# A change to a kernel

A Trainium2 kernel in Tile. Each change is traced through the code before it is run; then its result is given, and at the end why.

## The inputs

From the reference program:

~~~python
D_MODEL = 1024
BATCH = 1
SEQ = 1024
DEPTH = 1
DEC_BATCH = 1
DEC_SEQ = 1024
PAST_LEN = 128
HEAD_DIM = 64
N_HEADS = 8
N_KV = 2
GROUP = N_HEADS // N_KV
ATT_WIDTH = N_HEADS * HEAD_DIM
KV_WIDTH = N_KV * HEAD_DIM
GM_HEADS = 8
GM_HD = 64
GM_WIDTH = GM_HEADS * GM_HD
MIX_WIDTH = ATT_WIDTH + GM_WIDTH
IN_WIDTH = ATT_WIDTH + 2 * KV_WIDTH + 2 * GM_WIDTH
BLK = 128
WINDOW = 128
CHUNK = 128
N_BUCKETS = 32
MAX_DIST = 128
D_FF = int(math.ceil(8 * D_MODEL / 3 / 256) * 256)
EPS = 1e-6
NEG = -1e30
kernel_name = "hymba_style_window_gqa_gmlp_encoder"
_drawn_inputs = setup_inputs
def setup_inputs(seed: int = 0) -> dict:
    key = jax.random.key(seed)
    ks = jax.random.split(key, 20)
    f = jnp.float32
    nrm = lambda k, shape, s: jax.random.normal(k, shape, f) * s
    L = DEPTH
    return {
        "x_prompt": nrm(ks[0], (BATCH, SEQ, D_MODEL), 1.0),
        "x_sample": nrm(ks[1], (DEC_BATCH, DEC_SEQ, D_MODEL), 1.0),
        "rel_bias_table": nrm(ks[2], (N_BUCKETS, N_HEADS), 0.5),
        "norm1": 1.0 + nrm(ks[3], (L, D_MODEL), 0.05),
        "w_in": nrm(ks[4], (L, D_MODEL, IN_WIDTH), D_MODEL ** -0.5),
        "q_gain": 1.0 + nrm(ks[5], (L, HEAD_DIM), 0.05),
        "k_gain": 1.0 + nrm(ks[6], (L, HEAD_DIM), 0.05),
        "sink": nrm(ks[7], (L, N_HEADS), 0.5),
        "v_gain": 1.0 + nrm(ks[8], (L, GM_WIDTH), 0.05),
        "w_s": nrm(ks[9], (L, GM_HEADS, CHUNK, CHUNK), CHUNK ** -0.5),
        "b_s": 1.0 + nrm(ks[10], (L, GM_HEADS, CHUNK), 0.1),
        "attn_out_gain": 1.0 + nrm(ks[11], (L, ATT_WIDTH), 0.05),
        "gmlp_out_gain": 1.0 + nrm(ks[12], (L, GM_WIDTH), 0.05),
        "w_o": nrm(ks[13], (L, MIX_WIDTH, D_MODEL), MIX_WIDTH ** -0.5),
        "norm2": 1.0 + nrm(ks[14], (L, D_MODEL), 0.05),
        "w_gate": nrm(ks[15], (L, D_MODEL, D_FF), D_MODEL ** -0.5),
        "w_up": nrm(ks[16], (L, D_MODEL, D_FF), D_MODEL ** -0.5),
        "w_down": nrm(ks[17], (L, D_FF, D_MODEL), D_FF ** -0.5),
    }
def setup_inputs(seed=0):
    import zlib
    import numpy as np
    out = dict(_drawn_inputs(seed))
    spreads = {}
    factors = {'sink': 64.0, 'v_gain': 3.129, 'b_s': 3.565}
    for name, (base, spread) in spreads.items():
        noise = np.random.default_rng([zlib.crc32(name.encode()), seed]).standard_normal(out[name].shape)
        drawn = base * np.exp(spread * noise) if base else spread * noise
        out[name] = __import__('jax').numpy.asarray(drawn.astype(out[name].dtype))
    for name, factor in factors.items():
        out[name] = (out[name] * factor).astype(out[name].dtype)
    return out
~~~

## The kernel

This version passes the check below. Parts that the changes do not touch are left out, as marked.

~~~python
import math
from contextlib import ExitStack
import concourse.bass as bass
import concourse.tile as tile
from concourse import mybir
from concourse.masks import make_identity
from concourse._compat import with_exitstack
F32 = mybir.dt.float32
F32R = mybir.dt.float32r
F16 = mybir.dt.float16
AF = mybir.ActivationFunctionType
ALU = mybir.AluOpType
AX = mybir.AxisListType
P = 128
D = 1024
KD = D // P
NT = 16
TS = 8
NH = 8
NKV = 2
HD = 64
AW = 512
GW = 512
NF = 22
EPS = 1e-6
NEG = -1e30
SINK_CLAMP = 80.0
SQRT_2_PI = math.sqrt(2.0 / math.pi)
GROUP = 4
NFILL = 3
PT_L = (0, 3)
PG = 1
MIX_UP = 256.0
WO2_AT = (7, 10, 11, 13)
WO_LD = (5, 7, 10, 11)
WO_AT = (6, 8, 11, 12)
WO_NORM = 16384.0
H_NORM = 256.0
W_NORM = 16384.0
QK_UP = 4.0
QK_SC = QK_UP * QK_UP * math.sqrt(HD)
A_NORM = 16384.0
AT = dict(
    loadx=-43.881, xhi=-33.043, xlo=-30.276, rsum=-29.644, rpow=-29.313, proj=-23.505, pstep=0.544, evac=0.058, qksum=-15.892,
    scale=-12.631, turnq=-12.312, hi=-10.517, lo=-7.619, sc=0.192, tr=3.624, trd=4.116, pv=2.327, ex=2.811,
    norm=6.71, norm2=11.259, finish=17.507, finish_pow=17.97, finish2=40.676, gmf=-26.818, gmstep=2.858, ld_gv=-5.686, st1=1.728,
    ld_gu=21.124, sp_gv=-2.88, sp_gu=25.516, gvstep=0.02, gustep=0.288, st2=11.369,
)
DT = dict(
    ms0=-8.0, ms1=-7.5, mx0=-13.949, mx1=-11.679, xr0=-11.199, xr1=-7.545, ta=-5.743, tb=-3.638, tc=1.886, nu=8.268, nt=8.797, h0=10.459,
    p0=13, h1=14.83, p1=15.401, raw0=45.957, raw1=54.748, prep=52.704, preps=0.249, tl=57.369, tls=0.412, tk=58.051,
    tks=0.597, ul=64.811, uls=0.974, uk=67.481, uks=0.956,
)
TW = {
# ... lines 55 to 79 left out
):
    nc = tc.nc
    cp = ctx.enter_context(tc.tile_pool(name="cp", bufs=1))
    sm = ctx.enter_context(tc.tile_pool(name="sm", bufs=4))
    big = ctx.enter_context(tc.tile_pool(name="big", bufs=4))
    k4p = ctx.enter_context(tc.tile_pool(name="k4p", bufs=1))
    psm = ctx.enter_context(tc.tile_pool(name="psm", bufs=4, space=bass.MemoryType.PSUM))
    psx = ctx.enter_context(tc.tile_pool(name="psx", bufs=4, space=bass.MemoryType.PSUM))
    dr = ctx.enter_context(tc.tile_pool(name="dr", bufs=1, space=bass.MemoryType.DRAM))
    slots = {"L": 12, "M": 8, "XL": 3, "XN": 3, "S": 9}
    def k4(tag, name, shape=(P, D), dt=F32):
        return k4p.tile(list(shape), dt, tag=tag, name=name, bufs=slots[tag])
    def h16(name, shape=(P, KD, 512), dt=F32R):
        return big.tile(list(shape), dt, tag="h16", name=name)
    def backwards(ap):
        parts, (step, n) = ap.ap
        return bass.AP(tensor=ap.tensor, offset=ap.offset + (n - 1) * step, ap=[list(parts), [-step, n]])
    def small(name, w, bufs=2, dt=F32):
        return sm.tile([P, w], dt, tag=f"s_{name}", name=name, bufs=bufs)
    def mm(name, shape):
        return psm.tile(list(shape), F32, tag="mm", name=name)
    def xx(name, shape):
        return psx.tile(list(shape), F32, tag="xx", name=name)
    def split(hi, lo, src):
        nc.scalar.copy(hi, src)
        nc.vector.tensor_sub(lo, src, hi.bitcast(F32))
    def split16(hi, lo, src):
        nc.scalar.copy(hi, src)
        nc.vector.tensor_sub(lo, src, hi)
    def split_gain(hi, lo, src, gain):
        nc.scalar.mul(hi, src, gain)
        nc.vector.scalar_tensor_tensor(lo, src, gain, hi.bitcast(F32), ALU.mult, ALU.subtract)
    def split_gain16(hi, lo, src, gain):
        nc.scalar.mul(hi, src, gain)
        nc.vector.scalar_tensor_tensor(lo, src, gain, hi, ALU.mult, ALU.subtract)
    load = nc.sync.dma_start
    store = nc.sync.dma_start
    ident = cp.tile([P, P], F32, name="ident")
    make_identity(nc, ident)
    nhalf = cp.tile([P, 16], F32, name="nhalf")
    nc.gpsimd.memset(nhalf, -0.5)
    pm = cp.tile([P, 2], F32, name="pm")
    nc.gpsimd.memset(pm[:, 0:1], -0.5)
    nc.gpsimd.memset(pm[:, 1:2], 0.5)
    onec = cp.tile([P, P], F32, name="onec")
    nc.gpsimd.memset(onec, 1.0)
    cst = cp.tile([P, 3 * KD + 2 * NH + 2], F32, name="cst")
    nc.sync.dma_start(cst, consts)
    g1s, gos, n2g = (cst[:, n * KD : (n + 1) * KD] for n in range(3))
    sks, bss = (cst[:, 3 * KD + n * NH : 3 * KD + (n + 1) * NH] for n in range(2))
    qks = cst[:, 3 * KD + 2 * NH : 3 * KD + 2 * NH + 2]
    n2s = cp.tile([P, KD], F32, name="n2s")
    qkc = cp.tile([P, 16], F32, name="qkc")
# ... lines 133 to 136 left out
    nc.tensor.matmul(ps_qk, onec, qk2, start=True, stop=True)
# ... lines 138 to 149 left out
    skc = cp.tile([P, NH], F32, name="skc")
    nc.vector.tensor_scalar(skc, sks, -1.0, SINK_CLAMP, ALU.mult, ALU.add)
    def rsqrt_mean(name, ms, w, eps, up=1.0):
        t = small(name + "_e", w)
        if up == 1.0:
            nc.vector.tensor_scalar_add(t, ms, eps)
        else:
            nc.vector.tensor_scalar(t, ms, eps, up**-2, ALU.add, ALU.mult)
        r = small(name + "_r", w)
        nc.gpsimd.tensor_tensor(r, t, nhalf[:, :w], ALU.pow)
        return r
    mix_a = [dr.tile([P, AW], F32, name=f"mix_a{t}") for t in range(NT)]
    mix_g = [dr.tile([P, GW], F32, name=f"mix_g{t}") for t in range(NT)]
    x1_d = [dr.tile([P, D], F32, name=f"x1_d{t}") for t in range(NT)]
    t_d = [[dr.tile([P, 4, 512], F32, name=f"t_d{s}_{i}") for i in range(7)] for s in range(2)]
    act_d = [dr.tile([P, NF // 2, 2, 512], F32, name=f"act_d{i}") for i in range(7)]
    row_d = dr.tile([NH, 512], F32, name="row_d")
    rstd_all = cp.tile([P, NT], F32, name="rstd_all")
    rstd1 = [rstd_all[:, t : t + 1] for t in range(NT)]
    w_in_v = w_in.rearrange("(k p) c -> p k c", p=P)
# ... lines 170 to 172 left out
    hT = {}
    xst = {}
    def load_x(t):
        st = k4("XL", f"xs{t}", (P, KD, P))
        load(st, xT[t])
        xst[t] = st
    def split_x_hi(t):
        hi = k4("S", f"xh{t}", (P, KD, P), F32R)
        nc.scalar.copy(hi, xst[t])
        xst[t] = (xst[t], hi)
    def split_x_lo(t, eng=nc.vector):
        st, hi = xst.pop(t)
        lo = k4("S", f"xl{t}", (P, KD, P), F32R)
        eng.tensor_sub(lo, st, hi.bitcast(F32))
        hT[t] = lambda k: (hi[:, k, :], lo[:, k, :])
    def split_x(t):
        load_x(t)
        split_x_hi(t)
        split_x_lo(t)
    xms = {}
    xns = {}
    def rstd1_load(t, tag="XN"):
        xns[t] = k4(tag, f"xn{t}")
        load(xns[t], xn[t])
    def rstd1_sum(t):
        if t not in xns:
            rstd1_load(t)
        xt = xns.pop(t)
        xms[t] = small("x_ms", 1)
        nc.scalar.activation(xt, xt, AF.Square, scale=1.0 / 32.0, accum_out=xms[t])
    def rstd1_pow(t):
        e = small("x_e", 1)
        nc.vector.tensor_scalar_add(e, xms.pop(t), EPS)
        nc.gpsimd.tensor_tensor(rstd1[t], e, nhalf[:, :1], ALU.pow)
    def mm3(ps, x, w_hi, w_lo, first, last):
        xh, xl = x
        nc.tensor.matmul(ps, xh, w_hi, start=first, stop=False)
        nc.tensor.matmul(ps, xh, w_lo, start=False, stop=False)
        nc.tensor.matmul(ps, xl, w_hi, start=False, stop=last)
    def load_wq(k):
        st = k4("XN", f"wq{k}", (P, AW))
        load(st, w_in_v[:, k, 0:AW])
        split_gain(wq_hi[:, k, :], wq_lo[:, k, :], st, g1s[:, k : k + 1])
    def load_wkv(k0):
        st = k4("XN", f"wkv{k0}", (P, 4, 256))
        load(st, w_in_v[:, k0 : k0 + 4, AW : AW + 256])
        for j in range(4):
            k = k0 + j
            split_gain(wkv[:, 0, k, :], wkv[:, 1, k, :], st[:, j, :], g1s[:, k : k + 1])
    tabs = cp.tile([NKV * 16 + 1, NH], F32, name="tabs")
# ... lines 223 to 225 left out
    for k in range(KD):
# ... lines 227 to 242 left out
        if k == 2:
            ps_row = xx("ps_row", [NH, 512])
            nc.tensor.matmul(ps_row, tabs, oh, start=True, stop=True)
            rows = k4("S", "rows", (NH, 512))
            nc.vector.tensor_scalar_mul(rows, ps_row, bias_sc[0:NH])
            nc.gpsimd.dma_start(row_d, rows)
    for t in range(GROUP):
        hT[t] = lambda k, t=t: (his[k // 2][:, k % 2, t, :], los[k // 2][:, k % 2, t, :])
    for k0 in (0, 4):
        load_wkv(k0)
    for t in range(GROUP):
        rstd1_load(t, "L")
    bias = h16("bias", (P, NH, 384), F32)
    load(bias, bass.AP(tensor=row_d.tensor, offset=row_d.offset + 1, ap=[[1, P], [512, NH], [1, 384]]))
    junk = k4("S", "junk", (P, KD, P))
    vss = cp.tile([P, 2], F32, name="vss")
    nc.gpsimd.memset(vss, 0.0)
    nc.scalar.activation(junk, wkv[:, 0, :, P:256].bitcast(F32), AF.Square, accum_out=vss[:, 0:1])
    ps_v = xx("ps_v", [P, 2])
    nc.tensor.matmul(ps_v, onec, vss, start=True, stop=True)
    vtot = cp.tile([P, 1], F32, name="vtot")
    nc.vector.tensor_scalar_add(vtot, ps_v[:, 0:1], 1e-37)
    sv = cp.tile([P, 1], F32, name="sv")
    epsv = cp.tile([P, 1], F32, name="epsv")
    nc.gpsimd.tensor_tensor(sv, vtot, nhalf[:, :1], ALU.pow)
    nc.vector.tensor_scalar_mul(sv, sv, 512.0)
    nc.vector.tensor_scalar_min(epsv, sv, 1e18)
    nc.vector.tensor_mul(epsv, epsv, epsv)
    nc.vector.tensor_scalar_mul(epsv, epsv, EPS * MIX_UP**-2)
    kT = {}
    vS = {}
    def seq_tiles(s):
        kT[s] = k4("L", f"k{s}", (P, 2, TS * P), F16)
        vS[s] = k4("L", f"v{s}", (P, TS, 2, P), F16)
    qT = {}
    live = {}
    def proj_pieces(t):
        if t < GROUP:
            pq = pq0[t]
        else:
            pq = mm(f"pq{t}", [P, AW])
            for k in range(KD):
                mm3(pq, hT[t](k), wq_hi[:, k, :], wq_lo[:, k, :], k == 0, k == KD - 1)
                yield
        r1 = rstd1[t]
        qk = k4("S", f"qk{t}")
        nc.scalar.mul(
            qk[:, 0:AW].rearrange("p (j v d) -> p v j d", v=NKV, d=HD),
            pq.rearrange("p (v j d) -> p v j d", v=NKV, d=HD),
            r1,
        )
        pkv = (xx if t < GROUP else mm)(f"pkv{t}", [P, 256])
        live[t] = [qk, pkv]
        rs = small("rs", 1)
        nc.vector.tensor_mul(rs, r1, sv)
        live[t].append(rs)
        for k in range(KD):
            mm3(pkv, hT[t](k), wkv[:, 0, k, :], wkv[:, 1, k, :], k == 0, k == KD - 1)
            if k % 2:
                yield
    def proj_evac(t):
        s, i = divmod(t, TS)
        qk, pkv, rs = live[t]
        nc.scalar.mul(
            qk[:, AW : AW + P], pkv[:, 0:P], rstd1[t]
        )
        nc.scalar.mul(vS[s][:, i, 0, :], pkv[:, P:256], rs)
        sq = k4("XN", f"sq{t}")
        live[t].append(sq)
        nc.scalar.activation(sq[:, 0:640], qk[:, 0:640], AF.Square)
    def qk_sum(t):
        s, i = divmod(t, TS)
        qk, pkv, rs, sq = live[t]
        nc.vector.scalar_tensor_tensor(
            vS[s][:, i, 1, :], pkv[:, P:256], rs, vS[s][:, i, 0, :], ALU.mult, ALU.subtract
        )
        ss = small("qk_ss", 10)
        nc.vector.tensor_reduce(ss, sq[:, 0:640].rearrange("p (h d) -> p h d", d=HD), AX.X, ALU.add)
        live[t] = (qk, rsqrt_mean("qk", ss, 10, EPS * HD, 8.0))
    def qk_scale(t):
        qk, rqk = live[t]
        qd = qk[:, 0:640].rearrange("p (h d) -> p h d", d=HD)
        nc.vector.tensor_tensor(qd, qd, rqk[:, :, None].to_broadcast([P, 10, HD]), ALU.mult)
    def qk_turn(t):
        qk = live[t][0]
        pk = mm(f"pk{t}", [P, P])
        nc.tensor.transpose(pk, qk[:, AW:640], ident)
        pt = mm(f"pt{t}", [P, NH // 2, P])
        for j in range(NH // 2):
            nc.tensor.transpose(pt[:, j, :], qk[:, j * P : (j + 1) * P], ident)
        live[t] = (pk, pt)
    def qk_hi(t):
        s, i = divmod(t, TS)
        pk, pt = live[t]
        nc.scalar.mul(kT[s][:, 0, i * P : (i + 1) * P], pk, kgn)
        qT[t] = k4("S", f"qt{t}", (P, 2, NH // 2, P), F16)
        nc.scalar.mul(qT[t][:, 0], pt, qgn)
    def qk_lo(t):
        s, i = divmod(t, TS)
        pk, pt = live.pop(t)
        ks = slice(i * P, (i + 1) * P)
        nc.vector.scalar_tensor_tensor(
            kT[s][:, 1, ks], pk, kgn, kT[s][:, 0, ks], ALU.mult, ALU.subtract
        )
        nc.vector.scalar_tensor_tensor(
            qT[t][:, 1], pt, qgn, qT[t][:, 0], ALU.mult, ALU.subtract
        )
    ra_all = cp.tile([P, NT], F32, name="ra_all")
    class Attn:
        def __init__(self, t):
            self.t = t
            self.s, self.i = divmod(t, TS)
            self.lo_b, hi_b = max(self.i - 1, 0), min(self.i + 1, TS - 1)
            self.nb = hi_b - self.lo_b + 1
            self.W = self.nb * P
            self.off = (self.lo_b - self.i + 1) * P
            self.mn = small("mx", NH)
            self.sums = small("sums", NH)
            self.prs, self.pTs, self.phs = {}, {}, {}
# ... lines 362 to 384 left out
        def exps(self, hp):
            W = self.W
            sc = self.prs[hp]
            for v in range(NKV):
# ... lines 389 to 396 left out
                )
        def norm(self):
            self.e = e = small("ab", NH)
            nc.vector.tensor_tensor(e, self.mn, skc, ALU.min)
            nc.vector.tensor_add(e, e, sks)
            nc.scalar.activation(e, e, AF.Exp)
        def norm2(self):
            self.f = small("f", NH)
            nc.vector.tensor_add(self.e, self.sums, self.e)
            nc.vector.reciprocal(self.f, self.e)
        def turn(self, hp):
            W = self.W
            sc = self.prs.pop(hp)
            ph = k4("M", f"ph{self.t}_{hp}", (P, 2, 2, W), F16)
            nc.scalar.copy(ph[:, 0], sc[:, :, :W])
            nc.vector.tensor_sub(ph[:, 1], sc[:, :, :W], ph[:, 0])
            self.phs[hp] = ph
        def turn_dma(self, hp):
            ph, W = self.phs.pop(hp), self.W
            pT = k4("L" if hp in PT_L else "M", f"pT{self.t}_{hp}", (P, 2, 2, W), F16)
            dst = pT.rearrange("p c j (b q) -> p (c j b) q", q=P)
            load(dst, ph.rearrange("p c j w -> p (c j w)"), transpose=True)
            for v in range(NKV):
                self.pTs[v * GROUP + hp] = pT[:, :, v]
        def pv(self, h):
            if h == 0:
                self.po = mm(f"po{self.t}", [P, NH, HD])
            pT = self.pTs.pop(h)
            v = h // 4
            for b in range(self.nb):
                vh = vS[self.s][:, self.lo_b + b, 0, v * HD : (v + 1) * HD]
                vl = vS[self.s][:, self.lo_b + b, 1, v * HD : (v + 1) * HD]
                bs = slice(b * P, (b + 1) * P)
                nc.tensor.matmul(self.po[:, h, :], pT[:, 0, bs], vh, start=b == 0, stop=False)
                nc.tensor.matmul(self.po[:, h, :], pT[:, 0, bs], vl, start=False, stop=False)
                nc.tensor.matmul(self.po[:, h, :], pT[:, 1, bs], vh, start=False, stop=b == self.nb - 1)
        def finish(self):
            self.o = o = k4("L", f"o{self.t}", (P, 2, AW))
            nc.vector.tensor_tensor(
                o[:, 0].rearrange("p (h d) -> p h d", h=NH),
                self.po,
                self.f[:, :, None].to_broadcast([P, NH, HD]),
                ALU.mult,
            )
            self.ms = small("a_ms", 1)
            nc.scalar.activation(o[:, 1], o[:, 0], AF.Square, scale=1.0 / math.sqrt(AW), accum_out=self.ms)
        def finish_pow(self):
            t = small("a_e", 1)
            nc.vector.scalar_tensor_tensor(t, self.ms, MIX_UP**-2, epsv, ALU.mult, ALU.add)
            nc.gpsimd.tensor_tensor(ra_all[:, self.t : self.t + 1], t, nhalf[:, :1], ALU.pow)
        def finish2(self):
            store(mix_a[self.t], self.o[:, 0])
    wgl = {}
    gst = {}
    def load_gw(nm_, j):
        c0 = {"gv": 1280, "gu": 768}[nm_]
        gst[nm_, j] = k4("XL", f"st{nm_}{j}", (P, 2, 512))
        load(gst[nm_, j], w_in_v[:, 2 * j : 2 * j + 2, c0 : c0 + 512])
    def split_gw(nm_, k):
        if k == 0:
            wgl[nm_] = (h16(f"w{nm_}_hi"), h16(f"w{nm_}_lo"))
        hi, lo = wgl[nm_]
        split_gain(hi[:, k, :], lo[:, k, :], gst[nm_, k // 2][:, k % 2, :], g1s[:, k : k + 1])
    pxg = {}
    def gm_pieces(t, z):
        nm_ = ("gv", "gu")[z]
        if z == 0:
            pxg[t] = k4("S", f"xg{t}", (P, 2, GW))
        ps = mm(f"p{nm_}{t}", [P, GW])
        for k in range(KD):
            mm3(ps, hT[t](k), wgl[nm_][0][:, k, :], wgl[nm_][1][:, k, :], k == 0, k == KD - 1)
            yield
        if z:
            c = t % GROUP
            dst = grp[t // GROUP][0][c // 2][:, c % 2, :] if c else pxg[t][:, 1]
            nc.scalar.activation(dst, ps, AF.Gelu_apprx_tanh, scale=rstd1[t])
        elif t < NFILL:
            nc.scalar.mul(pxg[t][:, 0], ps, rstd1[t])
        else:
            nc.scalar.activation(pxg[t][:, 0], ps, AF.Gelu_apprx_tanh, scale=rstd1[t])
        yield
    def run(it, n=None):
        while n is None or n > 0:
            if next(it, "end") == "end":
                return False
            if n is not None:
                n -= 1
        return True
    seq_tiles(0)
    for t in range(GROUP):
# ... lines 487 to 489 left out
    def at(time, fn, *args):
        events.append((time, len(events), fn, args))
    att = {}
    fills = {}
    def start_attn(t):
        att[t] = Attn(t)
    def fill(t, n):
        if t not in fills:
            fills[t] = proj_pieces(t) if t < NT else gm_pieces(t - NT, 0)
        run(fills[t], n)
    def xlo(t):
        split_x_lo(t % NT)
    for t in range(NT):
        T = 8.0 * t
        R, Q, A = (T + TW.get((c, t), 0.0) for c in "RQA")
        if t < GROUP:
            at(-20.0 + t, lambda t: run(proj_pieces(t)), t)
            at(-16.0 + t + AT["st1"], proj_evac, t)
            at(-16.0 + t + AT["st1"], qk_sum, t)
        if t < GROUP - 1:
            at(-14.5 + t + AT["st2"], qk_scale, t)
            at(-14.0 + t + AT["st2"], qk_turn, t)
            at(-13.9 + t + AT["st2"], qk_hi, t)
            at(-13.5 + t + AT["st2"], qk_lo, t)
        if t == TS - 4:
            at(T, seq_tiles, 1)
        if t == NT - 3:
            for nm_ in ("gv", "gu"):
                for k in range(KD):
                    if k % 2 == 0:
                        at(T + AT["ld_" + nm_] + k * AT[nm_ + "step"], load_gw, nm_, k // 2)
                    at(T + AT["sp_" + nm_] + k * AT[nm_ + "step"], split_gw, nm_, k)
        if t >= GROUP:
            at(R + AT["loadx"], load_x, t)
            at(R + AT["xhi"], split_x_hi, t)
            at(R + AT["xlo"], xlo, t)
            at(R + AT["rsum"], rstd1_sum, t)
            at(R + AT["rpow"], rstd1_pow, t)
            for k in range(0, 13, PG):
                at(R + AT["proj"] + k * AT["pstep"], fill, t, PG)
            at(R + AT["proj"] + 12 * AT["pstep"] + AT["evac"], proj_evac, t)
            at(Q + AT["qksum"], qk_sum, t)
        if t >= GROUP - 1:
            at(Q + AT["scale"], qk_scale, t)
            at(Q + AT["turnq"], qk_turn, t)
            at(Q + AT["hi"], qk_hi, t)
            at(Q + AT["lo"], qk_lo, t)
        at(A - 0.01, start_attn, t)
        for h in range(NH):
            if h % 2:
                at(A + 7.5 + h + AT["pv"], lambda t, h: [att[t].pv(v * GROUP + h // 2) for v in range(NKV)], t, h)
                at(A + h - 0.5 + AT["sc"], lambda t, h: att[t].scores(h // 2), t, h)
                at(A + h + AT["ex"], lambda t, h: att[t].exps(h // 2), t, h)
                at(A + h + AT["tr"], lambda t, h: att[t].turn(h // 2), t, h)
                at(A + h + AT["trd"], lambda t, h: att[t].turn_dma(h // 2), t, h)
        for nm_ in ("norm", "norm2", "finish", "finish_pow", "finish2"):
            at(A + AT[nm_], lambda t, nm_: getattr(att[t], nm_)(), t, nm_)
    for t in range(NT, NT + NFILL):
        T = 8.0 * t
        at(T + AT["xhi"], load_x, t - NT)
        at(T + AT["xhi"], split_x_hi, t - NT)
        at(T + AT["xlo"], xlo, t)
        for k in range(9):
            at(T + AT["gmf"] + k * AT["gmstep"], fill, t, 1)
    events.sort(key=lambda e: e[:2])
    E = mybir.EngineType
    with tc.manual_schedule(engines={E.Pool}):
        for _, _, fn, args in events:
            fn(*args)
    ws_hi = k4("L", "ws_hi", (P, NH, P), F32R)
    ws_lo = k4("L", "ws_lo", (P, NH, P), F32R)
    st = k4("XL", "ws_st", (P, NH, P))
    load(st, wsT)
    split(ws_hi, ws_lo, st)
    vgs = k4("XN", "vgs", (P, GW))
# ... lines 565 to 575 left out
        xg = pxg.pop(t)
# ... lines 577 to 588 left out
    def gm_group(gi):
        run(gm_group_pieces(gi))
    def gm_group_pieces(gi):
        us, vh, vl = grp[gi]
        for h in range(NH):
# ... lines 594 to 599 left out
            for c2 in range(2):
                u2 = us[c2][:, :, h * HD : (h + 1) * HD]
                nc.vector.scalar_tensor_tensor(
                    u2, ps[:, c2 * 2 : c2 * 2 + 2, :], bss[:, h : h + 1], u2, ALU.add, ALU.mult
                )
            yield
        for c in range(GROUP):
            t = gi * GROUP + c
            g = us[c // 2][:, c % 2, :]
            jk = k4("S", f"gj{t}", (P, GW))
            ms = small("x_ms", 1)
            nc.scalar.activation(jk, g, AF.Square, scale=1.0 / math.sqrt(GW), accum_out=ms)
            rg = rsqrt_mean("v", ms, 1, EPS, MIX_UP)
            nc.vector.tensor_scalar_mul(jk, g, rg)
            store(mix_g[t], jk)
    wo = {}
    wss = cp.tile([P, KD], F32, name="wss")
    wgain = cp.tile([P, KD], F32, name="wgain")
    winv = cp.tile([P, 1], F32, name="winv")
    def wo_sum(k):
        st = k4("XN", f"wss{k}")
        load(st, w_o[k * P : (k + 1) * P, :])
        nc.scalar.activation(st, st, AF.Square, scale=gos[:, k : k + 1], accum_out=wss[:, k : k + 1])
    def wo_gain():
        ps = xx("ps_w", [P, KD])
        nc.tensor.matmul(ps, onec, wss, start=True, stop=True)
        tot = small("m", 1)
        nc.vector.tensor_reduce(tot, ps, AX.X, ALU.add)
        nc.vector.tensor_scalar_add(tot, tot, 1e-37)
        r = small("den", 1)
        nc.gpsimd.tensor_tensor(r, tot, nhalf[:, :1], ALU.pow)
        nc.gpsimd.tensor_tensor(winv, tot, pm[:, 1:2], ALU.pow)
        nc.vector.tensor_scalar_mul(winv, winv, 1.0 / (WO_NORM * MIX_UP))
        nc.vector.tensor_scalar_mul(r, r, WO_NORM)
# ... lines 634 to 637 left out
    def wo_load(k):
        wraw[k] = [k4("XN", f"wr{j}", (P, 2, 512)) for j in (k, k + 4)]
        for r, j in zip(wraw[k], (k, k + 4)):
            load(r, w_o[j * P : (j + 1) * P, :].rearrange("p (z d) -> p z d", z=2))
    def wo_step(k):
        r0, r1 = wraw[k]
        for r, j in ((r0, k), (r1, k + 4)):
            tc.keep_in_program_order(nc.scalar.mul(r, r, wgain[:, j : j + 1]))
        b11, b12, b21, b22 = r0[:, 0], r0[:, 1], r1[:, 0], r1[:, 1]
        split16(wo[0][0][:, k, :], wo[0][1][:, k, :], b11)
        split16(wo[2][0][:, k, :], wo[2][1][:, k, :], b21)
        nc.vector.tensor_sub(b11, b12, b11)
        nc.vector.tensor_sub(b12, b22, b12)
        nc.vector.tensor_sub(b22, b22, b11)
        nc.vector.tensor_sub(b21, b21, b22)
    def wo_step2(k):
        r0, r1 = wraw.pop(k)
        b11, b12, b21, b22 = r0[:, 0], r0[:, 1], r1[:, 0], r1[:, 1]
        for i, src in ((1, b22), (3, b12), (4, b11), (5, b21)):
            split16(wo[i][0][:, k, :], wo[i][1][:, k, :], src)
    def wo_last():
        wo[6] = [k4("L", f"wo6{c}", (P, 4, 512), F16) for c in "hl"]
        for z in range(2):
            st = k4("XN", f"wq_{z}", (P, 2, 512))
            r0 = (4 + 2 * z) * P
            load(st, w_o[r0 : r0 + 2 * P, 512:D].rearrange("(k p) d -> p k d", p=P))
            for j in range(2):
                k = 2 * z + j
                split_gain16(wo[6][0][:, k, :], wo[6][1][:, k, :], st[:, j], wgain[:, 4 + k : 5 + k])
    h2 = {}
    st_b = {}
    EARLY = [(0, 0), (0, 1), (1, 0), (1, 1)]
    kss = cp.tile([P, 8], F32, name="kss")
    winvs, wsc = {}, {}
    def early_sum(i):
        p, m = EARLY[i // 2]
        st = k4("XL", f"es{i}")
        load(st, (wg, wu)[m][2 * p + i % 2].rearrange("p k c -> p (k c)"))
        nc.scalar.activation(st, st, AF.Square, accum_out=kss[:, i : i + 1])
    def early_scale():
        ps = xx("ps_es", [P, 4, 2])
        nc.tensor.matmul(ps, onec, kss, start=True, stop=True)
        er = cp.tile([P, 2, 4], F32, name="es_er")
        e, r = er[:, 0], er[:, 1]
        nc.vector.tensor_reduce(e, ps, AX.X, ALU.add)
        nc.vector.tensor_scalar(e, e, W_NORM**-2, 1e-37, ALU.mult, ALU.add)
        nc.gpsimd.tensor_tensor(r, e, nhalf[:, 0:4], ALU.pow)
        nc.vector.tensor_mul(e, e, r)
        nc.vector.tensor_scalar_mul(e, e, n2r[:, 1:2])
        for j, key in enumerate(EARLY):
            wsc[key], winvs[key] = r[:, j : j + 1], e[:, j : j + 1]
    pairs = [(s * TS + q, s * TS + q + 4) for s in range(2) for q in range(4)]
    mixes, xrs, pms = {}, {}, {}
    def mix_load(t):
        mixes[t] = k4("XL", f"mix{t}")
        load(mixes[t][:, 0:AW], mix_a[t])
        load(mixes[t][:, AW:D], mix_g[t])
    def mix_scale(t):
        nc.scalar.mul(mixes[t][:, 0:AW], mixes[t][:, 0:AW], ra_all[:, t : t + 1])
    def xr_load(t):
        xrs[t] = k4("XN", f"xr{t}")
        load(xrs[t], xn[t])
# ... lines 700 to 722 left out
    def turn_b(n):
        sc, ops, done = st_b[n]
        a11, a12, p21, a22 = pms.pop(n)
        a21, s1, s2, s3, s4 = (sc[:, i] for i in range(5))
        nc.vector.tensor_sub(s3, a11, a21)
        nc.vector.tensor_sub(s2, s1, a11)
        split16(*ops[1], s2)
        nc.vector.tensor_sub(s4, a12, s2)
        split16(*ops[3], s3)
        done.extend((1, 3))
    def turn_c(n):
        sc, ops, done = st_b[n]
        assert 1 in done
        split16(*ops[4], sc[:, 1])
        split16(*ops[6], sc[:, 4])
        done.extend((4, 6))
# ... lines 739 to 774 left out
            wo_step(WO_AT.index(t))
        if t in WO2_AT:
            wo_step2(WO2_AT.index(t))
        if t in WO_LD:
            wo_load(WO_LD.index(t))
    def norm_pair(name, total, mul, width=1):
        e = cp.tile([P, 2 * width], F32, name=name + "_e")
        r = cp.tile([P, 2 * width], F32, name=name + "_r")
        for j in range(2):
            nc.vector.tensor_scalar(e[:, j : j + 1], total, mul, 1e-37, ALU.mult, ALU.add)
        nc.gpsimd.tensor_tensor(r, e, pm, ALU.pow)
        return r
    n2ss = small("m", 1)
    n2j = small("sums", KD)
    nc.scalar.activation(n2j, n2g, AF.Square, accum_out=n2ss)
    ps_n2 = xx("ps_n2", [P, 1])
    nc.tensor.matmul(ps_n2, onec, n2ss, start=True, stop=True)
    n2r = norm_pair("n2", ps_n2, H_NORM**-2)
    nc.vector.tensor_scalar_mul(n2s, n2g, n2r[:, 0:1])
    early_scale()
    def o_product(ops, i, ps, first, last):
        for k in range(4):
            mh, ml = ops[i][0][:, k, :], ops[i][1][:, k, :]
            wh, wl = wo[i][0][:, k, :], wo[i][1][:, k, :]
            more = dict(skip_group_check=not first)
            nc.tensor.matmul(ps, mh, wh, start=first and k == 0, stop=False, **more)
            nc.tensor.matmul(ps, mh, wl, start=False, stop=False, **more)
            nc.tensor.matmul(ps, ml, wh, start=False, stop=last and k == 3, **more)
    def o_norm(t):
        xt = x1s.pop(t)
        store(x1_d[t], xt)
        xs = k4("L", f"xs{t}")
        ms = small("a_ms", 1)
        nc.scalar.activation(xs, xt, AF.Square, scale=1.0 / 32.0, accum_out=ms)
        r2 = rsqrt_mean("a", ms, 1, EPS)
        nc.scalar.mul(xs, xt, r2)
        st_b["x", t] = xs
    def o_pair(n):
        def product(i, ps, first, last):
            tick(7 * n + i)
            assert i in st_b[n][2]
            o_product(st_b[n][1], i, ps, first, last)
# ... lines 817 to 820 left out
        def done(x, z, src):
            sl = slice(z * 512, (z + 1) * 512)
            nc.vector.scalar_tensor_tensor(x[:, sl], src, winv, x[:, sl], ALU.mult, ALU.add)
# ... lines 824 to 851 left out
    def o_h2(t):
        xs = st_b.pop(("x", t))
        hf = k4("L", f"hf{t}", (P, KD, P))
        for z in range(2):
            pt = xx(f"ph{t}_{z}", [P, 4, P])
            for j in range(4):
                k = z * 4 + j
                nc.tensor.transpose(pt[:, j, :], xs[:, k * P : (k + 1) * P], ident)
            for j in range(4):
                k = z * 4 + j
                nc.scalar.mul(hf[:, k, :], pt[:, j, :], n2s[:, k : k + 1])
        h2s[t] = hf
# ... lines 864 to 869 left out
        def put(op, src):
            if s == 0 and op < 4:
                if op % 2 == 0 and (s, op) not in tops:
                    top_pair(s, op)
                hi, lo = tops[s, op]
                split16(hi[:, :, cs], lo[:, :, cs], src)
            else:
                store(t_d[s][op][:, :, cs], src)
# ... lines 878 to 895 left out
    traw = {}
    def top_load(s, i, z, tag="XL"):
        traw[s, i, z] = k4(tag, f"tr{s}_{i}_{z}", (P, 2, 512))
        assert s == 0 or len(puts) == NT
        load(traw[s, i, z], t_d[s][i][:, 2 * z : 2 * z + 2, :])
    def top_pair(s, i):
        pair = h16(f"top{s}_{i}", (P, 2, 2, 4, 512), F16)
        for j in range(2):
            tops[s, i + j] = (pair[:, j, 0], pair[:, j, 1])
# ... lines 905 to 911 left out
        hi, lo = tops[s, i]
        convs.append((s, i, z))
        raw = traw.pop((s, i, z))
# ... lines 915 to 920 left out
    NP = NF // 2
    visits = [(0, (0,))] + [(p, (0, 1)) for p in range(1, NP)] + [(0, (1,))]
    mats = [(v, m, s) for v, (p, ss) in enumerate(visits) for s in ss for m in range(2)]
    def load_raw(key, tag=None):
        v, m = key
        p = visits[v][0]
        w = (wg, wu)[m]
        raws[key] = []
        for c in range(2):
            r = k4(tag or ("XL", "XN")[m], f"raw{v}_{m}_{c}", (P, KD, P))
            load(r, w[2 * p + c])
            raws[key].append(r)
    junk_e = []
    def square_sum(src, acc):
        if not junk_e:
            junk_e.append(k4("XN", "junk_e"))
        nc.scalar.activation(junk_e[0], src, AF.Square, accum_out=acc)
    def key_sum(key):
        ss = small("mx", 2)
        for c in range(2):
            square_sum(raws[key][c].rearrange("p k c -> p (k c)"), ss[:, c : c + 1])
        wsc[key] = ss
# ... lines 943 to 945 left out
        ps = xx(f"pks{p}_{m}", [P, 2])
        nc.tensor.matmul(ps, onec, ss, start=True, stop=True)
        tot = small("m", 1)
# ... lines 949 to 984 left out
    def product(key, s, i, ps, first, last):
        op = wops[key, i]
        th, tl = tops[s, i]
        assert s == 0 and i < 4 or (s, i, 1) in convs
        for k in range(4):
            more = dict(skip_group_check=not first)
            nc.tensor.matmul(ps, op[:, 0, k, :], th[:, k, :], start=first and k == 0, stop=False, **more)
            nc.tensor.matmul(ps, op[:, 0, k, :], tl[:, k, :], start=False, stop=False, **more)
            nc.tensor.matmul(ps, op[:, 1, k, :], th[:, k, :], start=False, stop=last and k == 3, **more)
    gates = {}
    last = {}
    def last_step(i):
        for fn in last.get(i, ()):
            fn()
    asum = [cp.tile([P, 2 * NP], F32, name=f"asum{s}") for s in range(2)]
    wdss = cp.tile([P, NF], F32, name="wdss")
    def wd_sum(c):
        st = k4("XL", f"wds{c}")
        load(st, wd[c * P : (c + 1) * P, :])
        nc.scalar.activation(st, st, AF.Square, accum_out=wdss[:, c : c + 1])
    wd_next = iter(range(NF))
    def wd_step():
        c = next(wd_next, None)
        if c is not None:
            wd_sum(c)
    def soon(key, i):
        if i == 0:
            load_raw(key, "XN")
        for j in {2: (0, 1), 3: (2, 3), 4: (4,), 5: (5,), 6: (6,)}.get(i, ()):
            prep_op(key, j)
    def matrix(n):
# ... lines 1016 to 1029 left out
        def prep(i):
# ... lines 1031 to 1069 left out
            if m == 1 and final:
                prep_op(nxt, i)
                if i == 5:
                    key_scale((v + 1, 1))
        def gate(dst, src):
            nc.scalar.activation(dst, src, AF.Silu, scale=iv)
        def up(g, src):
            nc.vector.scalar_tensor_tensor(g, src, iv, g, ALU.mult, ALU.mult)
        def mul(i, ps, first, last):
            if n < 6:
                tick(56 + 7 * n + i)
            product(key, s, i, ps, first, last)
# ... lines 1082 to 1128 left out
    def do(time, fn, *args):
        side.append((time, len(side), fn, args))
    def tick(time):
        while side and side[0][0] <= time:
            _, _, fn, args = side.pop(0)
            fn(*args)
    for n, pair in enumerate(pairs):
        T = 7 * n
# ... lines 1137 to 1155 left out
    for k in range(14):
        do(DT["ul"] + k * DT["uls"], top_load, 1, k // 2, k % 2)
        do(DT["uk"] + k * DT["uks"], top_conv, 1, k // 2, k % 2)
    side.sort(key=lambda e: e[:2])
    for n in range(len(pairs)):
        o_pair(n)
    tick(56)
    def all_sum(name, cols, mul):
        w = cols.shape[1]
        ps = xx(f"ps{name}", [P, w])
        nc.tensor.matmul(ps, onec, cols, start=True, stop=True)
        tot = cp.tile([P, 1], F32, name=name + "_t")
        nc.vector.tensor_reduce(tot, ps, AX.X, ALU.add)
        return norm_pair(name, tot, mul)
    wds = []
    blocks = [p for p, ss in visits if 1 in ss]
    def load_wd(p):
        if p < 4:
            if p % 2 == 0:
                wds.append(h16(f"wd{p}", (P, 2, 2, 2, 512), F32))
                wds.append(wds[-1])
            blk = wds[p][:, p % 2]
# ... lines 1178 to 1180 left out
        for j in range(2):
            c = 2 * blocks[p] + j
            load(parts[j], wd[c * P : (c + 1) * P, :].rearrange("p (z d) -> p z d", z=2))
        wblk[p] = parts
    wblk = {}
    asc, dinv = {}, {}
    wdr = []
    def act_scale(s):
        asc[s] = all_sum(f"asr{s}", asum[s], A_NORM**-2)
        dinv[s] = cp.tile([P, 1], F32, name=f"dinv{s}")
        nc.vector.tensor_mul(dinv[s], asc[s][:, 1:2], wdr[0][:, 1:2])
    def down_prep(i, p, late=None):
        st = k4("XN" if late is not None and p % 2 else "XL", f"as{i}_{p}", (P, 2, 512))
        load(st, act_d[i][:, blocks[p]])
        if i == 0:
            load_wd(p)
        x1, x2 = wblk[p][0][:, 0], wblk[p][0][:, 1]
        x3, x4 = wblk[p][1][:, 0], wblk[p][1][:, 1]
        a = k4("S", f"a{i}_{p}", (P, 2, 2, 512), F16)
        w = {0: x1, 2: x3, 3: x2, 5: x3, 4: x1, 6: x4}.get(i)
        if i == 1:
            wt = k4("M", f"wt{p}", (P, 512))
            w = wt
            nc.vector.tensor_sub(x1, x2, x1)
            nc.vector.tensor_sub(w, x4, x1)
            nc.vector.tensor_sub(x3, x3, w)
        elif i == 3:
            nc.vector.tensor_sub(w, x4, x2)
        wop = k4("M", f"wop{i}_{p}", (P, 2, 512), F16)
        split_gain16(wop[:, 0], wop[:, 1], w, wdr[0][:, 0:1])
        def split_act(s):
            split_gain16(a[:, 0, s], a[:, 1, s], st[:, s], asc[s][:, 0:1])
        if late is None:
            split_act(0)
            split_act(1)
        else:
            split_act(0)
            late.append(lambda: split_act(1))
        return a, wop
# ... lines 1220 to 1232 left out
    LEAD = 5
# ... lines 1234 to 1242 left out
    def rows_of(b, i):
        h, z = corner[i]
        s, q = divmod(b, 4)
        return s * TS + h * 4 + q, slice(z * 512, (z + 1) * 512)
    def y_load(i):
        if i in (2, 6):
            yb = h16(f"yb{i}", (P, 8, 512), F32)
            ys = [yb[:, b] for b in range(8)]
        else:
            pairs = [k4("XN" if c < 3 else "S", f"y{i}_{c}", (P, 2, 512)) for c in range(4)]
            ys = [pairs[b // 2][:, b % 2] for b in range(8)]
        for b in range(8):
            t, sl = rows_of(b, i)
            load(ys[b], x1_d[t][:, sl])
        return ys
# ... lines 1258 to 1307 left out
_OUT_SHAPE = (NT, P, D)
# ... lines 1309 to 1324 left out
def _layout(inputs):
# ... lines 1326 to 1328 left out
    xT = x.reshape(NT, P, KD, P).transpose(0, 3, 2, 1)
    def cols(w):
        return w[0].reshape(KD, P, NF, P).transpose(2, 1, 0, 3)
    def per_part(v):
        return v.reshape(-1, P).T
# ... lines 1334 to 1353 left out
def kernel(**inputs):
# ... lines 1355 to 1360 left out
    for name, a in _layout(inputs):
        arrays[f"in_{name}_dram"] = a
        args.append(
            nc.dram_tensor(f"in_{name}_dram", a.shape, _mybir.dt.from_np(a.dtype), kind="ExternalInput").ap()
        )
    args.append(nc.dram_tensor("out_0_dram", _OUT_SHAPE, F32, kind="ExternalOutput").ap())
# ... lines 1367 to 1372 left out
~~~

## The check

Each version is built for the chip and then run in the instruction-level simulator with its race detector on. The run must end, and the outputs must be finite and agree with the reference within bounds. A version can fail by a data race, a semaphore race, a deadlock, NaN or inf, wrong values, a read of memory that it has not written, or a refusal by the build. The simulator fills memory that was never written with NaN and refuses most reads of bytes that still belong to an earlier tile. Tile gives a tile its slot at its first write; tiles of one tag take their slots in the order in which the code first writes them, while other ready work may be reordered; a deadlock over slots is found when the kernel is built. The race detector takes semaphore waits and drains, with what follows from them, as order. Queue order serves between TensorE's matmuls and transposes, except in the row-tile case below; on another engine it does not order a compute instruction's write after an earlier compute instruction's read, whatever the distance. It also counts as data races, when nothing orders them, two engines on one PSUM bank and 32-partition quadrant, reads included; two matmuls from different row tiles of one tiling mode into one bank and quadrant; and two Pool instructions in which different Q7 cores both read or both write the same 16 partitions, the cores being counted from each operand's start partition. A wait on an engine's compute instruction covers its earlier compute instructions. Most reads of SBUF or PSUM bytes last written under another tensor's name are refused, padding included.

## Change 1, to the kernel above

~~~diff
--- before.py
+++ after.py
@@ -40,11 +40,13 @@
 QK_UP = 4.0
 QK_SC = QK_UP * QK_UP * math.sqrt(HD)
 A_NORM = 16384.0
+X_NORM = 16384.0
+NCOL = 152
 AT = dict(
     loadx=-43.881, xhi=-33.043, xlo=-30.276, rsum=-29.644, rpow=-29.313, proj=-23.505, pstep=0.544, evac=0.058, qksum=-15.892,
     scale=-12.631, turnq=-12.312, hi=-10.517, lo=-7.619, sc=0.192, tr=3.624, trd=4.116, pv=2.327, ex=2.811,
-    norm=6.71, norm2=11.259, finish=17.507, finish_pow=17.97, finish2=40.676, gmf=-26.818, gmstep=2.858, ld_gv=-5.686, st1=1.728,
-    ld_gu=21.124, sp_gv=-2.88, sp_gu=25.516, gvstep=0.02, gustep=0.288, st2=11.369,
+    norm=6.71, norm2=11.259, finish=17.507, finish_pow=17.97, finish2=40.676, gmf=-24.0, xg=-10.5, ghi=-32.5, glo=-30.3, sm_gv=-4.5, sc_gv=-2.9, sm_gu=22.0, sc_gu=24.5, gmstep=2.858, ld_gv=-5.686, st1=1.728,
+    ld_gu=21.124, sp_gv=-1.8, sp_gu=25.2, gvstep=0.02, gustep=0.288, st2=11.369,
 )
 DT = dict(
     ms0=-8.0, ms1=-7.5, mx0=-13.949, mx1=-11.679, xr0=-11.199, xr1=-7.545, ta=-5.743, tb=-3.638, tc=1.886, nu=8.268, nt=8.797, h0=10.459,
@@ -114,6 +116,12 @@
         nc.vector.scalar_tensor_tensor(lo, src, gain, hi, ALU.mult, ALU.subtract)
     load = nc.sync.dma_start
     store = nc.sync.dma_start
+    cols = cp.tile([P, NCOL], F32, name="cols")
+    used = [0]
+    def col(n):
+        used[0] += n
+        assert used[0] <= NCOL
+        return cols[:, used[0] - n : used[0]]
     ident = cp.tile([P, P], F32, name="ident")
     make_identity(nc, ident)
     nhalf = cp.tile([P, 16], F32, name="nhalf")
@@ -185,11 +193,27 @@
         lo = k4("S", f"xl{t}", (P, KD, P), F32R)
         eng.tensor_sub(lo, st, hi.bitcast(F32))
         hT[t] = lambda k: (hi[:, k, :], lo[:, k, :])
+    xg = col(2 * NT).rearrange("p (a t) -> p a t", a=2)
+    def x_scale():
+        ps = xx("ps_x", [P, NT])
+        nc.tensor.matmul(ps, onec, ms_all, start=True, stop=True)
+        nc.vector.tensor_scalar(xg[:, 1], ps, D * X_NORM**-2, 1e-37, ALU.mult, ALU.add)
+        nc.gpsimd.tensor_tensor(xg[:, 0], xg[:, 1], nhalf[:, :NT], ALU.pow)
+        nc.vector.tensor_mul(xg[:, 1], xg[:, 1], xg[:, 0])
+    def split_g_hi(t):
+        st = xst[t]
+        x16 = k4("S", f"x16_{t}", (P, 2, KD, P), F16)
+        nc.scalar.mul(x16[:, 0], st, xg[:, 0, t : t + 1])
+        xst[t] = (st, x16)
+    def split_g_lo(t):
+        st, x16 = xst.pop(t)
+        nc.vector.scalar_tensor_tensor(x16[:, 1], st, xg[:, 0, t : t + 1], x16[:, 0], ALU.mult, ALU.subtract)
+        hT[t] = lambda k: (x16[:, 0, k, :], x16[:, 1, k, :])
     def split_x(t):
         load_x(t)
-        split_x_hi(t)
-        split_x_lo(t)
-    xms = {}
+        split_g_hi(t)
+        split_g_lo(t)
+    ms_all = col(NT)
     xns = {}
     def rstd1_load(t, tag="XN"):
         xns[t] = k4(tag, f"xn{t}")
@@ -198,11 +222,10 @@
         if t not in xns:
             rstd1_load(t)
         xt = xns.pop(t)
-        xms[t] = small("x_ms", 1)
-        nc.scalar.activation(xt, xt, AF.Square, scale=1.0 / 32.0, accum_out=xms[t])
+        nc.scalar.activation(xt, xt, AF.Square, scale=1.0 / 32.0, accum_out=ms_all[:, t : t + 1])
     def rstd1_pow(t):
         e = small("x_e", 1)
-        nc.vector.tensor_scalar_add(e, xms.pop(t), EPS)
+        nc.vector.tensor_scalar_add(e, ms_all[:, t : t + 1], EPS)
         nc.gpsimd.tensor_tensor(rstd1[t], e, nhalf[:, :1], ALU.pow)
     def mm3(ps, x, w_hi, w_lo, first, last):
         xh, xl = x
@@ -255,15 +278,15 @@
     bias = h16("bias", (P, NH, 384), F32)
     load(bias, bass.AP(tensor=row_d.tensor, offset=row_d.offset + 1, ap=[[1, P], [512, NH], [1, 384]]))
     junk = k4("S", "junk", (P, KD, P))
-    vss = cp.tile([P, 2], F32, name="vss")
+    vss = col(2)
     nc.gpsimd.memset(vss, 0.0)
     nc.scalar.activation(junk, wkv[:, 0, :, P:256].bitcast(F32), AF.Square, accum_out=vss[:, 0:1])
     ps_v = xx("ps_v", [P, 2])
     nc.tensor.matmul(ps_v, onec, vss, start=True, stop=True)
-    vtot = cp.tile([P, 1], F32, name="vtot")
+    vtot = col(1)
     nc.vector.tensor_scalar_add(vtot, ps_v[:, 0:1], 1e-37)
-    sv = cp.tile([P, 1], F32, name="sv")
-    epsv = cp.tile([P, 1], F32, name="epsv")
+    sv = col(1)
+    epsv = col(1)
     nc.gpsimd.tensor_tensor(sv, vtot, nhalf[:, :1], ALU.pow)
     nc.vector.tensor_scalar_mul(sv, sv, 512.0)
     nc.vector.tensor_scalar_min(epsv, sv, 1e18)
@@ -446,17 +469,39 @@
             nc.gpsimd.tensor_tensor(ra_all[:, self.t : self.t + 1], t, nhalf[:, :1], ALU.pow)
         def finish2(self):
             store(mix_a[self.t], self.o[:, 0])
-    wgl = {}
-    gst = {}
+    wgl, graw, gsc = {}, {}, {}
+    gss = col(2 * KD)
+    asum = [cp.tile([P, NF], F32, name=f"asum{s}") for s in range(2)]
+    r1g = {nm_: asum[z][:, 0:NT] for z, nm_ in enumerate(("gv", "gu"))}
     def load_gw(nm_, j):
         c0 = {"gv": 1280, "gu": 768}[nm_]
-        gst[nm_, j] = k4("XL", f"st{nm_}{j}", (P, 2, 512))
-        load(gst[nm_, j], w_in_v[:, 2 * j : 2 * j + 2, c0 : c0 + 512])
+        if j == 0:
+            graw[nm_] = h16(f"raw{nm_}", (P, KD, 512), F32)
+        load(graw[nm_][:, 2 * j : 2 * j + 2], w_in_v[:, 2 * j : 2 * j + 2, c0 : c0 + 512])
+    def sum_gw(nm_, j):
+        c = KD * (nm_ == "gu") + 2 * j
+        for k in (2 * j, 2 * j + 1):
+            jk = k4("XL", f"jg{nm_}{k}", (P, 512))
+            nc.scalar.activation(
+                jk, graw[nm_][:, k], AF.Square, scale=g1s[:, k : k + 1], accum_out=gss[:, c + k % 2 : c + k % 2 + 1]
+            )
+    def scale_gw(nm_):
+        c = KD * (nm_ == "gu")
+        ps = xx(f"ps_{nm_}", [P, KD])
+        nc.tensor.matmul(ps, onec, gss[:, c : c + KD], start=True, stop=True)
+        q = col(6 + KD)
+        nc.vector.tensor_reduce(q[:, 0:1], ps, AX.X, ALU.add)
+        for n in range(2):
+            nc.vector.tensor_scalar(q[:, 2 + n : 3 + n], q[:, 0:1], W_NORM**-2, 1e-37, ALU.mult, ALU.add)
+        nc.gpsimd.tensor_tensor(q[:, 4:6], q[:, 2:4], pm, ALU.pow)
+        nc.vector.tensor_scalar_mul(q[:, 6:], g1s, q[:, 4:5])
+        gsc[nm_] = q
+        nc.vector.scalar_tensor_tensor(r1g[nm_], rstd_all, q[:, 5:6], xg[:, 1], ALU.mult, ALU.mult)
     def split_gw(nm_, k):
         if k == 0:
-            wgl[nm_] = (h16(f"w{nm_}_hi"), h16(f"w{nm_}_lo"))
-        hi, lo = wgl[nm_]
-        split_gain(hi[:, k, :], lo[:, k, :], gst[nm_, k // 2][:, k % 2, :], g1s[:, k : k + 1])
+            wgl[nm_] = h16(f"w{nm_}16", (P, KD, 2, 512), F16)
+        w = wgl[nm_][:, k]
+        split_gain16(w[:, 0], w[:, 1], graw[nm_][:, k], gsc[nm_][:, 6 + k : 7 + k])
     pxg = {}
     def gm_pieces(t, z):
         nm_ = ("gv", "gu")[z]
@@ -464,16 +509,16 @@
             pxg[t] = k4("S", f"xg{t}", (P, 2, GW))
         ps = mm(f"p{nm_}{t}", [P, GW])
         for k in range(KD):
-            mm3(ps, hT[t](k), wgl[nm_][0][:, k, :], wgl[nm_][1][:, k, :], k == 0, k == KD - 1)
+            mm3(ps, hT[t](k), wgl[nm_][:, k, 0], wgl[nm_][:, k, 1], k == 0, k == KD - 1)
             yield
         if z:
             c = t % GROUP
             dst = grp[t // GROUP][0][c // 2][:, c % 2, :] if c else pxg[t][:, 1]
-            nc.scalar.activation(dst, ps, AF.Gelu_apprx_tanh, scale=rstd1[t])
+            nc.scalar.activation(dst, ps, AF.Gelu_apprx_tanh, scale=r1g[nm_][:, t : t + 1])
         elif t < NFILL:
-            nc.scalar.mul(pxg[t][:, 0], ps, rstd1[t])
+            nc.scalar.mul(pxg[t][:, 0], ps, r1g[nm_][:, t : t + 1])
         else:
-            nc.scalar.activation(pxg[t][:, 0], ps, AF.Gelu_apprx_tanh, scale=rstd1[t])
+            nc.scalar.activation(pxg[t][:, 0], ps, AF.Gelu_apprx_tanh, scale=r1g[nm_][:, t : t + 1])
         yield
     def run(it, n=None):
         while n is None or n > 0:
@@ -497,8 +542,6 @@
         if t not in fills:
             fills[t] = proj_pieces(t) if t < NT else gm_pieces(t - NT, 0)
         run(fills[t], n)
-    def xlo(t):
-        split_x_lo(t % NT)
     for t in range(NT):
         T = 8.0 * t
         R, Q, A = (T + TW.get((c, t), 0.0) for c in "RQA")
@@ -518,11 +561,14 @@
                 for k in range(KD):
                     if k % 2 == 0:
                         at(T + AT["ld_" + nm_] + k * AT[nm_ + "step"], load_gw, nm_, k // 2)
+                        at(T + AT["sm_" + nm_] + k * AT[nm_ + "step"], sum_gw, nm_, k // 2)
                     at(T + AT["sp_" + nm_] + k * AT[nm_ + "step"], split_gw, nm_, k)
+                at(T + AT["sc_" + nm_], scale_gw, nm_)
+            at(T + AT["xg"], x_scale)
         if t >= GROUP:
             at(R + AT["loadx"], load_x, t)
             at(R + AT["xhi"], split_x_hi, t)
-            at(R + AT["xlo"], xlo, t)
+            at(R + AT["xlo"], split_x_lo, t)
             at(R + AT["rsum"], rstd1_sum, t)
             at(R + AT["rpow"], rstd1_pow, t)
             for k in range(0, 13, PG):
@@ -547,8 +593,8 @@
     for t in range(NT, NT + NFILL):
         T = 8.0 * t
         at(T + AT["xhi"], load_x, t - NT)
-        at(T + AT["xhi"], split_x_hi, t - NT)
-        at(T + AT["xlo"], xlo, t)
+        at(T + AT["ghi"], split_g_hi, t - NT)
+        at(T + AT["glo"], split_g_lo, t - NT)
         for k in range(9):
             at(T + AT["gmf"] + k * AT["gmstep"], fill, t, 1)
     events.sort(key=lambda e: e[:2])
@@ -613,9 +659,9 @@
             nc.vector.tensor_scalar_mul(jk, g, rg)
             store(mix_g[t], jk)
     wo = {}
-    wss = cp.tile([P, KD], F32, name="wss")
-    wgain = cp.tile([P, KD], F32, name="wgain")
-    winv = cp.tile([P, 1], F32, name="winv")
+    wss = col(KD)
+    wgain = col(KD)
+    winv = col(1)
     def wo_sum(k):
         st = k4("XN", f"wss{k}")
         load(st, w_o[k * P : (k + 1) * P, :])
@@ -667,7 +713,7 @@
     h2 = {}
     st_b = {}
     EARLY = [(0, 0), (0, 1), (1, 0), (1, 1)]
-    kss = cp.tile([P, 8], F32, name="kss")
+    kss = col(8)
     winvs, wsc = {}, {}
     def early_sum(i):
         p, m = EARLY[i // 2]
@@ -778,8 +824,8 @@
         if t in WO_LD:
             wo_load(WO_LD.index(t))
     def norm_pair(name, total, mul, width=1):
-        e = cp.tile([P, 2 * width], F32, name=name + "_e")
-        r = cp.tile([P, 2 * width], F32, name=name + "_r")
+        e = col(2 * width)
+        r = col(2 * width)
         for j in range(2):
             nc.vector.tensor_scalar(e[:, j : j + 1], total, mul, 1e-37, ALU.mult, ALU.add)
         nc.gpsimd.tensor_tensor(r, e, pm, ALU.pow)
@@ -996,7 +1042,6 @@
     def last_step(i):
         for fn in last.get(i, ()):
             fn()
-    asum = [cp.tile([P, 2 * NP], F32, name=f"asum{s}") for s in range(2)]
     wdss = cp.tile([P, NF], F32, name="wdss")
     def wd_sum(c):
         st = k4("XL", f"wds{c}")
@@ -1164,7 +1209,7 @@
         w = cols.shape[1]
         ps = xx(f"ps{name}", [P, w])
         nc.tensor.matmul(ps, onec, cols, start=True, stop=True)
-        tot = cp.tile([P, 1], F32, name=name + "_t")
+        tot = col(1)
         nc.vector.tensor_reduce(tot, ps, AX.X, ALU.add)
         return norm_pair(name, tot, mul)
     wds = []
@@ -1187,7 +1232,7 @@
     wdr = []
     def act_scale(s):
         asc[s] = all_sum(f"asr{s}", asum[s], A_NORM**-2)
-        dinv[s] = cp.tile([P, 1], F32, name=f"dinv{s}")
+        dinv[s] = col(1)
         nc.vector.tensor_mul(dinv[s], asc[s][:, 1:2], wdr[0][:, 1:2])
     def down_prep(i, p, late=None):
         st = k4("XN" if late is not None and p % 2 else "XL", f"as{i}_{p}", (P, 2, 512))
~~~

### Trace

1. The diff, hunk by hunk.
   - Constants: `X_NORM`, `NCOL = 152`; new event times `xg`, `ghi`, `glo`, `sm_*`, `sc_*`; moved `gmf`, `sp_gv`, `sp_gu`.
   - `cols` [P,152] in `cp`, handed out by `col(n)`.
   - `x_scale`, `split_g_hi`, `split_g_lo`: one S tile of F16 `(P,2,KD,P)` replaces two S tiles; one `xx` bank for `ps_x`.
   - `split_x` uses the new splits. `ms_all` (16 columns) replaces `xms`.
   - `vss`, `vtot`, `sv`, `epsv` become columns.
   - gMLP weights: `raw{nm}` and `w{nm}16` in tag h16, scratch `jg*` in XL, banks `ps_gv`/`ps_gu`, gains `q`; `asum` moves earlier and lends columns 0:16 to `r1g`.
   - `gm_pieces` operands and scales. Events added; `xlo` removed.
   - `wss`, `wgain`, `winv`, `kss`, `norm_pair`, `all_sum`, `dinv` use columns.

2. Does `col` run out of its 152 columns? The printed calls are xg 32, ms_all 16 (48), v group 5 (53), gss 16 (69), two `q` of 14 (97), wss+wgain+winv 17 (114), kss 8 (122), n2 pair 4 (126). Each `act_scale` takes 1+4+1, twice, which makes 138. A wd total through `all_sum` would add 5, giving 143. `key_scale` is partly left out; its visible total is `small("m", 1)`, so no printed line shows it taking columns. The printed sum stays below the assert.

3. Space. `cols` is 608 bytes per partition. It replaces about twenty small `cp` tiles, each padded to at least 32 bytes. `asum` keeps its width, since NF = 22 = 2*NP. The x16 tile is 2·8·128·2 = 4096 bytes, the S size. `w..16` is 8·2·512·2 = 16384 bytes, the h16 size, and `raw..` is 8·512·4 = 16384. `jg` at 2048 bytes fits XL. No tag grows.

4. Is every column of `ms_all` written before `x_scale` reads all 16? `x_scale` is at 104−10.5 = 93.5. `rstd1_sum(15)` is at 120−29.644 = 90.356 plus its TW entry, and tile 14 is eight units earlier. The TW table and the sums for t<4 are left out. With the base times the read follows by 3.1 units; only a late TW shift above that would reverse it, and no printed line shows one. The same holds for `rstd_all`, read at 101.1 after `rstd1_pow(15)` at 90.7.

5. Scale arithmetic for x. The activation gives the mean square per row, the ones matmul adds 128 rows, and times D/X_NORM² gives ||X||²/X_NORM². The power −0.5 gives X_NORM/||X||, about 16384/362 = 45, and `xg[:, 1]` times it gives the inverse. A single element cannot exceed 16384 in fp16. `xT` and `xn` of tile t hold the same tokens, if the left-out `xn` layout is the plain one that `rstd1` already relies on. All partitions get the same factor, so the transposed tile may use it.

6. Weight scale. `gss` columns: c = 2j for gv, 8+2j for gu, plus k%2; j = 0..3 fills all eight for each. `q[:,0]` is the total, `q[:,2:4]` two copies, and pow with `pm` = (−0.5, 0.5) gives W/||w|| and ||w||/W. `q[:,6:]` is eight gains; `split_gw` reads 6+k, up to 13 of 0..13. `q[:,1]` is never read. `r1g` = rstd·||w||/W·||X||/X_NORM undoes both gains. At k=7 the gain is about 16384/22.6 = 725 on elements near 1/32, so hi is near 23 and lo near 0.01, inside fp16 for both.

7. Operand rules. The Pool operations touch only SBUF columns, with `nhalf[:, :16]` and `pm` of matching width, all from partition 0, so each Q7 core stays on its own partitions. `tensor_scalar` and the reduce read one PSUM input each. `mm3` now has F16 on both sides for gMLP, while the projection keeps F32R on both. `split_x_hi`/`split_x_lo` remain for t≥4 in the projection. Legal.

8. Event order of the gMLP weights. gv: loads 98.314 to 98.43, sums 99.5 to 99.62, scale 101.1, splits 102.2 to 102.34, first fill 128−24 = 104. gu: loads 125.124, 125.70, 126.28, 126.85; sums 126.0, 126.58, 127.15, 127.73; scale 128.5; splits 129.2 to 131.2. Each sum follows its own load, and each split follows the scale. For x of tile 0: load 94.96, hi 95.5 (after `x_scale` at 93.5), lo 97.7, used from 104. Tile 2: load 110.96, hi 111.5, lo 113.7, fill from 120. Closed by these numbers.

9. Can the earlier h16 request deadlock? `rawgv` is first written at 98.3, while `wq_hi` (if it lies in h16; its allocation is left out) is read until about 96.5+7·0.544 = 100.3 by projection 15. The load must wait for those matmuls. Do they wait for anything behind it? They need `hT[15]`, split by 89.7, and `pq15` in mm, whose slot comes from earlier tiles: `pk13`/`pt13` released at 96.4. None needs an XL, h16 or xx tile first written behind that load. Pool is in program order, and the gv pow at 101.1 waits on the load, but the Pool operations the projection needs are at 90.7 or before. PE may run the projection matmuls, because other engines are not in the manual schedule.

10. XL order: `xs0` (95) before that load, then eight `jg` (99.5) and `xs1` (103) behind it. `xs0` frees after 97.7, and each `jg` frees after its own activation. The xx tile `ps_gv` delays later scores, yet nothing before it needs those. The next h16 tiles: wgv16 at 102.2 needs a second slot, `wq_lo`, free by the same projection; rawgu at 125.1 may take the one `rawgv` left; wgu16 at 129.2 has another slot freed by the weights or by bias. Two earlier wide tiles per matrix become one raw that dies at its split plus one lasting, so later demand falls.

11. Shared tiles. `asum[z][:, 0:16]` is written at scale time, read by `gm_pieces`, and later overwritten by accumulators; it is one tile under one name, with dependencies tracked. `all_sum` reads all 22 columns, which the accumulators had to fill before the change too. `cols` likewise keeps one name, and any ordering between accesses to it runs forward in program order, so it forms no cycle. The outer `xg` and the local `xg = pxg.pop(t)` in `gm_chain` are separate.

12. Does any gMLP tile keep an unscaled `hT`? Fills 0..2 go through `split_g_lo`, and the later ones through `split_x`, now the scaled form. The calling lines are left out. A tile still carrying F32R from the projection would break this, but the printed reload of tiles 0..2 and the role of `split_x` suggest otherwise.

13. Weighing. No fault was found. The riskiest new access is the read of all `ms_all` columns at 93.5, closed by `rsum=-29.644` for tile 15 as far as the unseen TW permits. Next come the early h16 request, closed by projection 15 needing nothing behind it, and the column budget. Forecast: passes.

Verdict before the run: it passes the check (chance of passing: 80 in 100).

### Result

The version passed the check.

## Why change 1 passed

A near version read memory that it had not written, or went out of bounds:

~~~text
RuntimeError: Attempt to read data for sbuf tensor cols_75 (id: 6) accessed memory that's partially uninitialized
~~~

From that version to this one:

~~~diff
--- before.py
+++ after.py
@@ -46,6 +46,6 @@
     loadx=-43.881, xhi=-33.043, xlo=-30.276, rsum=-29.644, rpow=-29.313, proj=-23.505, pstep=0.544, evac=0.058, qksum=-15.892,
     scale=-12.631, turnq=-12.312, hi=-10.517, lo=-7.619, sc=0.192, tr=3.624, trd=4.116, pv=2.327, ex=2.811,
-    norm=6.71, norm2=11.259, finish=17.507, finish_pow=17.97, finish2=40.676, gmf=-24.0, xg=-10.5, ghi=-32.5, glo=-30.3, sm_gv=-4.5, sc_gv=-2.9, sm_gu=22.0, sc_gu=23.5, gmstep=2.858, ld_gv=-5.686, st1=1.728,
-    ld_gu=21.124, sp_gv=-1.8, sp_gu=25.0, gvstep=0.02, gustep=0.288, st2=11.369,
+    norm=6.71, norm2=11.259, finish=17.507, finish_pow=17.97, finish2=40.676, gmf=-24.0, xg=-10.5, ghi=-32.5, glo=-30.3, sm_gv=-4.5, sc_gv=-2.9, sm_gu=22.0, sc_gu=24.5, gmstep=2.858, ld_gv=-5.686, st1=1.728,
+    ld_gu=21.124, sp_gv=-1.8, sp_gu=25.2, gvstep=0.02, gustep=0.288, st2=11.369,
 )
 DT = dict(
~~~

The easiest place to break is the read of `gss[:, c : c + KD]` in `scale_gw`: eight columns of the shared tile `cols`, filled by four `sum_gw` events. The event times alone decide which is traced first. For gu, T = 104, and the last `sum_gw` (k = 6) stands at 104 + 22.0 + 6·0.288 = 127.728. With `sc_gu=24.5` the scale is at 128.5, so all eight columns are written before the ones matmul reads them. The splits start at 129.2.

The near version has `sc_gu=23.5`, which puts the scale at 127.5. Only j = 0, 1, 2 have run (126.0, 126.576, 127.152), and gu's last two columns are unwritten. A write that comes later in the code gives the earlier read nothing to wait for. The message says that a read of `cols_75` met "partially uninitialized" memory. It names the tensor but not the instruction, so the `ps_gu` matmul is likely the reader. The other differing value, `sp_gu`, puts the first split at 129.0, already after that scale.

The deciding rule comes from the check: no read of unwritten memory. For gv the sums end at 99.62 and the scale is at 101.1.

The trace in hindsight. The forecast was right. Step 8 decided it: gu sums end at 127.73 and the scale is at 128.5, a margin of 0.77. The near version's 127.5 falls 0.23 too early. Step 13 ranked the `ms_all` read riskiest, with a base gap of 3.14. The `gss` read had the smaller base margin.

The column sum recounts to 138, or 143 with a wd total.

Steps 2, 4, 9, 10 and 12 rested partly on left-out lines: `key_scale`, the TW table, the wide-tile allocations and the callers of `split_x`. The pass settles that the columns suffice, that `ms_all` is full when read, that no slot deadlock arises and that the values agree. The order on a chip is not run.

To carry over. When timed events fill columns of a shared tile and another event reads the whole range, compute the time of the last filling event, step included, and compare it with the reader's time for each matrix separately.
